# A change to a kernel

A Trainium2 kernel in Tile. Each change is traced through the code before it is run; then its result is given, and at the end why.

## The inputs

From the reference program:

~~~python
D_MODEL = 1024
BATCH = 1
SEQ = 512
DEPTH = 2
HEAD_DIM = 64
A_GROUPS = 4
A_WIDTH = A_GROUPS * HEAD_DIM
A_CHUNK = 128
B_HEADS = 4
B_WIDTH = B_HEADS * HEAD_DIM
RET_CHUNK = 128
ROPE_BASE = 10000.0
C_HEADS = 8
C_KV_HEADS = 2
C_WIDTH = C_HEADS * HEAD_DIM
C_KV_WIDTH = C_KV_HEADS * HEAD_DIM
CMP_BLOCK = 32
CMP_STRIDE = 16
SEL_BLOCK = 64
N_SEL = 8
WINDOW = 512
Q_BLOCK = 128
D_MIX = A_WIDTH + B_WIDTH + C_WIDTH
IN_COLS = 2 * A_WIDTH + 4 * B_WIDTH + C_WIDTH + 6 * C_KV_WIDTH + 3 * C_HEADS
D_FF = 2816
CONV_WIDTH = 3
DN_ALPHA = (2 * DEPTH) ** 0.25
DN_BETA = (8 * DEPTH) ** -0.25
LN_EPS = 1e-5
NEG = -1e30
BIG = 1e30
kernel_name = 'hymba_style_gmlp_retnet_nsa_deepnorm_block'
_first_inputs = setup_inputs
_narrow_inputs = setup_inputs
~~~

The reference program's inputs, by name, type and shape:

~~~text
x: float32 [1, 512, 1024]
c: float32 [1, 1024]
w_ada: float32 [2, 1024, 6144]
b_ada: float32 [2, 6144]
w_in: float32 [2, 1024, 2840]
a_ln_g: float32 [2, 4, 64]
a_ln_b: float32 [2, 4, 64]
a_ws: float32 [2, 4, 128, 128]
a_bs: float32 [2, 4, 128]
b_gn_g: float32 [2, 4, 64]
b_gn_b: float32 [2, 4, 64]
c_pos_k: float32 [2, 32, 64]
c_w1_k: float32 [2, 2048, 64]
c_w2_k: float32 [2, 64, 64]
c_pos_v: float32 [2, 32, 64]
c_w1_v: float32 [2, 2048, 64]
c_w2_v: float32 [2, 64, 64]
w_out: float32 [2, 1024, 1024]
ln1_g: float32 [2, 1024]
ln1_b: float32 [2, 1024]
w_up: float32 [2, 1024, 5632]
conv_w: float32 [2, 3, 5632]
conv_b: float32 [2, 5632]
w_down: float32 [2, 2816, 1024]
ln2_g: float32 [2, 1024]
ln2_b: float32 [2, 1024]
~~~

## The kernel

This version passes the check below. Parts that the changes do not touch are left out, as marked.

~~~python
import math
from contextlib import ExitStack
import numpy as np
import concourse.bass as bass
import concourse.tile as tile
from concourse import mybir
from concourse._compat import with_exitstack
F32 = mybir.dt.float32
F32R = mybir.dt.float32r
BF16 = mybir.dt.bfloat16
AF = mybir.ActivationFunctionType
OP = mybir.AluOpType
AX = mybir.AxisListType
P = 128
S = 512
D = 1024
NT = S // P
KD = D // P
L = 2
HD = 64
IN_COLS = 2840
DFF = 2816
NFF = DFF // P
EPS = 1e-5
ALPHA = (2 * L) ** 0.25
NEG = -1e30
NCMP = 31
PB = 5
C_ZA, C_QB, C_KB, C_VB, C_GB = 0, 512, 768, 1024, 1280
C_QC, C_KCM, C_VCM, C_KSL, C_VSL, C_KWN, C_VWN = 1536, 2048, 2176, 2304, 2432, 2560, 2688
_TABS = [("ident", P), ("cs", NT * 64), ("zx", 8), ("cdec", 2),
         ("m01", 32), ("gmask", P), ("vm", 2), ("cmask", P), ("mcmp", S)]
TAB = {}
# ... lines 34 to 37 left out
NTAB = _o
UNDO = [float(np.exp(-P * np.log1p(-np.exp2(-5.0 - h)))) for h in range(4)]
KTAB = TAB["cmask"][0]
def _tables():
    t = np.zeros((P, NTAB), np.float32)
    def put(name, a):
        a0, a1 = TAB[name]
        t[:, a0:a1] = np.asarray(a, np.float32).reshape(P, a1 - a0)
# ... lines 46 to 70 left out
class Weights:
    AHEAD = 2
    on_pool = ("rq", "rk", "rv", "rg", "wo")
    def __init__(self, nc, pool, jobs):
        self.nc, self.pool, self.jobs = nc, pool, jobs
        self.i = 0
        self.raw = {}
        self.parts = {}
        self.slots = {}
    def load(self, i):
        if i >= len(self.jobs) or i in self.raw or i in self.parts:
            return
        t = self.pool.tile([P, 1024], F32, tag="wraw", name="wraw", bufs=3)
        for view, src in self.jobs[i][2]:
            self.nc.sync.dma_start(view(t), src)
        self.raw[i] = t
    def split(self, i):
        if i >= len(self.jobs) or i in self.parts:
            return
        key, n, srcs = self.jobs[i]
        self.load(i)
        t = self.raw.pop(i)
        if n == "raw":
# ... lines 94 to 97 left out
        else:
            hi = self.pool.tile([P, 1024], F32R, tag="whi", name="whi", bufs=3)
            lo = self.pool.tile([P, 1024], F32R, tag="wlo", name="wlo", bufs=3)
# ... lines 101 to 109 left out
    def next(self, key, ahead=AHEAD, loads=3):
# ... lines 111 to 117 left out
        for j in range(i + 1, i + 1 + ahead):
            if j < len(self.jobs) and self.jobs[j][1] != "raw":
                for j2 in range(i + 1, j):
                    self.load(j2)
                self.split(j)
        for j in range(i + 1, i + 1 + loads - raw):
            self.load(j)
        return r
@with_exitstack
def tile_trunk(ctx, tc, I, tab, out, dbg=None, layers=L):
    nc = tc.nc
    V, A, G, T = nc.vector, nc.scalar, nc.gpsimd, nc.tensor
    const = ctx.enter_context(tc.tile_pool(name="const", bufs=1))
    wpool = ctx.enter_context(tc.tile_pool(name="w", bufs=2))
    pool = ctx.enter_context(tc.tile_pool(name="sb", bufs=1))
    psum = ctx.enter_context(tc.tile_pool(name="ps", bufs=8, space=bass.MemoryType.PSUM))
    def ps():
        return psum.tile([P, 512], F32, tag="ps", name="ps")
    def t2(dt=F32):
        return pool.tile([P, 512], dt, tag="t2", name="t2", bufs=4)
    def m4(name):
        return pool.tile([P, 1024], F32, tag="m4", name=name, bufs=5)
    def big(name, dt=F32):
        return pool.tile([P, 13 * P], dt, tag="big", name=name, bufs=4)
    def pt(dt=F32):
        return pool.tile([P, 512], dt, tag="p", name="pt", bufs=PB)
    def hA(name, dt=F32R):
        return pool.tile([P, 4, 512], dt, tag="hA", name=name, bufs=4)
    def hB(name, dt=F32R):
        return pool.tile([P, 4, 512], dt, tag="hB", name=name, bufs=4)
    def h4(name, dt=F32R):
        return pool.tile([P, 2, 512], dt, tag="h4", name=name, bufs=1)
    def load(dst, src):
        tc.keep_in_program_order(nc.sync.dma_start(dst, src))
    def show(name, ap):
        if dbg is not None and name in dbg:
            nc.sync.dma_start(dbg[name], ap)
    def mark(name):
        if dbg is not None and "_mark" in dbg:
            dbg["_mark"](nc, name)
    def sub(o, a, hi):
        V.tensor_tensor(o, a, hi.bitcast(F32), op=OP.subtract)
    jobs = []
    def in_src(l, c0, w):
        return I["w_in"][l].rearrange("(k p) n -> p k n", p=P)[:, :, c0:c0 + w]
    def job_cols(key, l, parts, k0=0, k1=KD):
        tot = sum(w for _, w in parts)
        kk = k1 - k0
        srcs = []
        off = 0
        for c0, w in parts:
            srcs.append((lambda t, off=off, w=w, tot=tot, kk=kk:
                         t[:, :kk * tot].rearrange("p (k n) -> p k n", k=kk)[:, :, off:off + w],
                         in_src(l, c0, w)[:, k0:k1, :]))
            off += w
        jobs.append((key, kk * tot, srcs))
    ADA_RUNS = {0: (0, D), 1: (3 * D, 4 * D), 2: (2 * D, 5 * D)}
    WO_EARLY = 1
    WO_ORDER = ([(cc, h) for h in range(2) for cc in range(WO_EARLY)] +
                [(cc, h) for cc in range(WO_EARLY, 4) for h in range(2)])
    ADA_AT = [n for n in range(4, 60) if n % 8 != 7]
    def ada_jobs(l, bank):
        wa = I["w_ada"][l].rearrange("(p k) n -> p k n", k=KD)
        return [(("ada", l, bank, k, h), "raw", [(lambda t: t[:, :D], wa[:, k, c0:c0 + D])])
                for k in range(KD) for h, c0 in enumerate(ADA_RUNS[bank])] + [None, None]
    def job_tm(key, l, parts):
        for h in range(2):
            job_cols(key + (h,), l, parts, 4 * h, 4 * h + 4)
    def job_rows(key, ap, r0, ncol, c0, nr):
        srcs = [(lambda t: t[:, :nr * ncol].rearrange("p (k n) -> p k n", k=nr),
                 ap[r0:r0 + nr * P, c0:c0 + ncol].rearrange("(k p) n -> p k n", p=P))]
        jobs.append((key, nr * ncol, srcs))
    VGK = ((0, 3), (3, 6), (6, 8))
# ... lines 191 to 226 left out
    cin = const.tile([P, KD], F32, name="cin")
    nc.sync.dma_start(cin, I["c"].rearrange("b (p k) -> p (b k)", k=KD))
    ce = const.tile([P, KD], F32, name="ce")
    A.activation(ce, cin, AF.Exp, scale=-1.0)
    V.tensor_scalar(ce, ce, 1.0, None, op0=OP.add)
    V.reciprocal(ce, ce)
    V.tensor_tensor(ce, ce, cin, op=OP.mult)
    tb = const.tile([P, KTAB], F32, name="tb")
    def tabv(name):
        a, b = TAB[name]
        return tb[:, a:b]
# ... lines 238 to 240 left out
    identb = const.tile([P, P], BF16, name="identb")
    cmaskb = const.tile([P, P], BF16, name="cmaskb")
    mcmpb = const.tile([P, S], BF16, name="mcmpb")
    mhalf = const.tile([P, 16], F32, name="mhalf")
    def tables():
        load(tb[:, P:], tab[:, P:KTAB])
        tm_, tm2 = t2()[:, :P], t2()
        load(tm_, tab[:, KTAB:KTAB + P])
        load(tm2, tab[:, KTAB + P:])
        G.tensor_copy(identb, ident)
        G.tensor_copy(cmaskb, tm_)
        G.tensor_copy(mcmpb, tm2)
        G.memset(mhalf, -0.5)
    ones = const.tile([P, 32], F32, name="ones")
    V.memset(ones, 1.0)
    ones_row = const.tile([1, P], F32, name="ones_row")
    V.memset(ones_row, 1.0)
    XA = const.tile([P, NT, D], F32, name="xa")
    X = [XA[:, t, :] for t in range(NT)]
    def bcast_row(dst, src):
        load(dst, src[None, :].to_broadcast([P, src.shape[0]]))
    def ada_bank(l, bank):
        pm = ps()
        bt = ada_bias(l, bank)
        for k in range(KD):
            for h in range(2):
                raw = ws.next(("ada", l, bank, k, h))
                for a2 in range(2):
                    a = 2 * h + a2
                    T.matmul(pm[32 * a:32 * a + 32, :], ce[:, k:k + 1].to_broadcast([P, 32]), raw[:, a2 * 512:(a2 + 1) * 512],
                             start=(k == 0), stop=(k == KD - 1), tile_position=(0, 32 * a))
                yield
        yield from ada_finish(l, bank, pm, bt)
    def ada_dve(l, bank):
# ... lines 275 to 288 left out
        for a in range(4):
            T.matmul(pm[32 * a:32 * a + 32, :], ones, accs[a // 2][:, (a % 2) * 512:(a % 2 + 1) * 512],
                     start=True, stop=True, tile_position=(0, 32 * a))
        yield
        yield from ada_finish(l, bank, pm, bt)
    def ada_bias(l, bank):
        bt = pool.tile([P, 512], F32, tag="adab", name="adab", bufs=1)
        for a in range(4):
            c0 = ADA_RUNS[bank][a // 2] + 512 * (a % 2)
            nc.gpsimd.dma_start(bt[32 * a:32 * a + 32, :], I["b_ada"][l][None, c0:c0 + 512].to_broadcast([32, 512]))
        return bt
    def ada_finish(l, bank, pm, bt):
        ms = pool.tile([P, 512], F32, tag="modg", name="modg", bufs=1) if bank == 2 else bt
        V.tensor_tensor(ms, pm, bt, op=OP.add)
        res = ms
        yield
        if bank != 2:
            pc = ps()
            for j in range(4):
                T.transpose(pc[:, j * P:(j + 1) * P], ms[:, j * P:(j + 1) * P], ident)
            res = pool.tile([P, 2, KD], F32, tag="modc", name="modc", bufs=3)
            V.tensor_copy(res.rearrange("p s (a j) -> p (s a) j", j=4),
                          pc.rearrange("p (j s x) -> p s j x", j=4, s=4)[:, :, :, 0])
            V.tensor_scalar(res[:, 1, :], res[:, 1, :], 1.0, None, op0=OP.add)
        ada_out[l, bank] = res
        yield
    ada_out = {}
    IN_HALVES = 4
    START_AT = 2
    SCALE_POOL = 0
    R_ENG = V
    FILL_RATE = 1.0
    N_ENG, N_ENG2 = V, V
    LAST = 4
    TC, TD, TE = 512, D, 512
    def ada_ahead(l):
        for bank in range(3):
            yield from ada_dve(l, bank)
    def run(g):
        for _ in g:
            pass
    def params(l):
        rows = t2()[:68, :P]
        for j, nm in enumerate(("ln1_g", "ln1_b", "ln2_g", "ln2_b")):
            nc.sync.dma_start(rows[8 * j:8 * j + 8, :], I[nm][l].rearrange("(k p) -> k p", p=P))
        for j, nm in enumerate(("c_pos_k", "c_pos_v")):
            nc.sync.dma_start(rows[32 + 16 * j:48 + 16 * j, :],
                              I[nm][l].rearrange("(m a) d -> m (a d)", a=2))
        nc.sync.dma_start(rows[64:68, :], I["a_bs"][l])
        cw = t2()[:44, :].rearrange("k (w p) -> k w p", w=4)
        nc.sync.dma_start(cw[:, 0:3, :], I["conv_w"][l].rearrange("w (k p) -> k w p", p=P))
        nc.sync.dma_start(cw[:, 3, :], I["conv_b"][l].rearrange("(k p) -> k p", p=P))
        pp = ps()
        T.transpose(pp[:, 0:68], rows, ident[:68, :68])
        for j in range(4):
            T.transpose(pp[:, 68 + 44 * j:112 + 44 * j], cw[:, j, :], ident[:44, :44])
        cols = pool.tile([P, 244], F32, tag="pcol", name="pcol", bufs=1)
        V.tensor_copy(cols, pp[:, :244])
        return dict(ln1g=cols[:, 0:8], ln1b=cols[:, 8:16], ln2g=cols[:, 16:24], ln2b=cols[:, 24:32],
                    pos=[cols[:, 32:48], cols[:, 48:64]], bs=cols[:, 64:68],
                    cw=cols[:, 68:244].rearrange("p (w k) -> p w k", w=4))
    def affine(mc, g=None, b=None):
        ab = pool.tile([P, 2, KD], F32, tag="ab", name="ab", bufs=1)
        if g is None:
            V.tensor_copy(ab[:, 0, :], mc[:, 1, :])
            V.tensor_copy(ab[:, 1, :], mc[:, 0, :])
        else:
            V.tensor_tensor(ab[:, 0, :], mc[:, 1, :], g, op=OP.mult)
            V.tensor_tensor(ab[:, 1, :], mc[:, 1, :], b, op=OP.mult)
            V.tensor_tensor(ab[:, 1, :], ab[:, 1, :], mc[:, 0, :], op=OP.add)
        return ab
    def to_h(t, src, ab, hh, hl):
        for q in range(2):
            pb = ps()
            for j in range(4):
                c = 4 * q + j
                T.transpose(pb[:, j * P:(j + 1) * P], src[:, c * P:(c + 1) * P], ident)
            h32 = t2()
            for j in range(4):
                c = 4 * q + j
                o, i = h32[:, j * P:(j + 1) * P], pb[:, j * P:(j + 1) * P]
                if j % 2:
                    A.activation(o, i, AF.Identity, bias=ab[:, 1, c:c + 1], scale=ab[:, 0, c:c + 1])
                else:
                    V.tensor_scalar(o, i, ab[:, 0, c:c + 1], ab[:, 1, c:c + 1], op0=OP.mult, op1=OP.add)
            hi = hh[q].rearrange("p j n -> p (j n)")[:, t * 512:(t + 1) * 512]
            A.copy(hi, h32)
            sub(hl[q].rearrange("p j n -> p (j n)")[:, t * 512:(t + 1) * 512], h32, hi)
    def mm3(o, lh, ll, rh, rl, first, last):
        T.matmul(o, lh, rh, start=first, stop=False)
        T.matmul(o, lh, rl, start=False, stop=False)
        T.matmul(o, ll, rh, start=False, stop=last)
    def hpart(h, k):
        return h[k // 4][:, k % 4, :]
    def htok(h, k, t0, t1):
        j = k % 4
        v = h[k // 4].rearrange("p j n -> p (j n)").rearrange("p (t j n) -> p t j n", t=NT, n=P)
        return v[:, t0, j, :] if t1 == t0 + 1 else v[:, t0:t1, j, :]
    def norm64(x, gt, bt_, eng):
        xg = x.rearrange("p (n d) -> p n d", d=HD)
        ng = 8
        st = pool.tile([P, 4, ng], F32, tag="nst", name="nst", bufs=2)
        V.reduce_sum(st[:, 0, :], xg, axis=AX.X)
        V.tensor_scalar(st[:, 1, :], st[:, 0, :], -1.0 / HD, None, op0=OP.mult)
        V.tensor_tensor(xg, xg, st[:, 1, :, None].to_broadcast([P, ng, HD]), op=OP.add)
        sq = t2()
        A.activation(sq, x, AF.Square)
        V.reduce_sum(st[:, 2, :], sq.rearrange("p (n d) -> p n d", d=HD), axis=AX.X)
        V.tensor_scalar(st[:, 2, :], st[:, 2, :], 1.0 / HD, EPS, op0=OP.mult, op1=OP.add)
        G.tensor_tensor(st[:, 3, :], st[:, 2, :], mhalf[:, :ng], op=OP.pow)
        V.tensor_tensor(xg, xg, st[:, 3, :, None].to_broadcast([P, ng, HD]), op=OP.mult)
        xn = x.rearrange("p (n f) -> p n f", f=256)
        eng.tensor_tensor(xn, xn, gt[:, None, :].to_broadcast([P, 2, 256]), op=OP.mult)
        eng.tensor_tensor(xn, xn, bt_[:, None, :].to_broadcast([P, 2, 256]), op=OP.add)
    def compress_load(l):
        w1 = []
        for nm in ("c_w1_k", "c_w1_v"):
            w = big("w1")[:, :1024].rearrange("p (m e) -> p m e", m=16)
            load(w, I[nm][l].rearrange("(m p) e -> p m e", p=P))
            w1.append(w)
        w2 = pool.tile([P, 2, 256], F32, tag="al", name="cw2", bufs=1)[:64, :, :P]
        load(w2[:, 0, 0:64], I["c_w2_k"][l])
        load(w2[:, 0, 64:128], I["c_w2_k"][l])
        load(w2[:, 1, 0:64], I["c_w2_v"][l])
        return w1, w2
    def compress_in(pk, pos):
        F = big("F")[:, :1024].rearrange("p (h g n m) -> p h g n m", h=2, g=2, n=32)
        for h in range(2):
            for g in range(2):
                for a in range(2):
                    src = pk[64 * g:64 * g + 64, :].rearrange("p (n m a) -> p a n m", n=32, a=2)[:, a]
                    V.tensor_tensor(F[64 * a:64 * a + 64, h, g], src,
                                    pos[64 * a:64 * a + 64, None, 8 * h:8 * h + 8].to_broadcast([64, 32, 8]),
                                    op=OP.add)
        return F
    def compress_mm(F, w1):
        pc = ps()
        for m in range(16):
            h = m // 8
            T.matmul(pc[:64, :62], w1[:, m, :], F[:, h, :, h:h + 31, m % 8], start=(m == 0), stop=(m == 15))
        return pc
    for l in range(layers):
        mark(f"{l}ada")
        if l == 0:
            hh = [hA("hh0"), hA("hh1")]
            hl = [hA("hl0"), hA("hl1")]
        else:
            hh, hl = nxt_h
        def hx(h, k, t0, t1):
            return htok(h, k, t0, t1) if l else hpart(h, k)[:, t0 * P:t1 * P]
        def fm(key, o, part=None, wt=None):
            wt = wt or ws.next(key)
            n0, n1 = (0, 512) if part is None else (256 * part, 256 * part + 256)
            for k in range(KD):
                c = slice(k * P, (k + 1) * P)
                oo = o[:, n0:n1].rearrange("p (t n) -> p t n", n=P) if l else o[:, n0:n1]
                mm3(oo, wt[0][:, c], wt[1][:, c], hx(hh, k, n0 // P, n1 // P), hx(hl, k, n0 // P, n1 // P),
                    k == 0 and n0 == 0, k == KD - 1 and n1 == 512)
            return wt
        def tm(wt, o, t, n, k0, k1, first, last):
            wh, wl = [w[:, :(k1 - k0) * n].rearrange("p (k n) -> p k n", n=n) for w in wt]
            for k in range(k0, k1):
                a, b = hx(hh, k, t, t + 1), hx(hl, k, t, t + 1)
                T.matmul(o, a, wh[:, k - k0, :], start=(first and k == 0), stop=False)
                T.matmul(o, a, wl[:, k - k0, :], start=False, stop=False)
                T.matmul(o, b, wh[:, k - k0, :], start=False, stop=(last and k == KD - 1))
        def tm_all(key, done):
            wts = []
            for tp in range(2):
                bank = ps()
                for h in range(2):
                    if not tp:
                        wts.append(ws.next(key + (h,)))
                    for s_ in range(2):
                        tm(wts[h], bank[:, s_ * 256:(s_ + 1) * 256], 2 * tp + s_, 256, 4 * h, 4 * h + 4,
                           s_ == 0, s_ == 1)
                        if h and s_:
                            done(tp, bank)
                        yield
        mark(f"{l}in")
        Q = [hB("q0"), hB("q1")] if l else None
        def put_q(r, pq):
            qa, qb = Q[0][:, r, :], Q[1][:, r, :]
            A.activation(qa[0:64], pq[0:64], AF.Copy, scale=HD ** -0.5)
            A.activation(qb[64:128], pq[64:128], AF.Copy, scale=HD ** -0.5)
            V.scalar_tensor_tensor(qa[64:128], pq[0:64], HD ** -0.5, qa[0:64].bitcast(F32),
                                   op0=OP.mult, op1=OP.subtract)
            V.scalar_tensor_tensor(qb[0:64], pq[64:128], HD ** -0.5, qb[64:128].bitcast(F32),
                                   op0=OP.mult, op1=OP.subtract)
        cmp_ps = []
        if l:
            par = next_par
            keys = [("kc", l), ("vc", l)] + [("q", l, r) for r in range(4)]
            banks, wts = [], []
            for j in range(IN_HALVES):
                if j == 2:
                    last_h()
                banks.append(ps())
                wts.append(fm(keys[j], banks[j], 0))
            if IN_HALVES <= 2:
                last_h()
            w1, w2 = compress_load(l)
            for j in range(6):
                if j < IN_HALVES:
                    fm(keys[j], banks[j], 1, wts[j])
                else:
                    banks.append(ps())
                    fm(keys[j], banks[j])
                if j < 2:
                    cmp_ps.append(compress_in(banks[j], par["pos"][j]))
                else:
                    put_q(j - 2, banks[j])
        else:
            ab = pool.tile([P, 2, KD], F32, tag="ab", name="ab", bufs=1)
            wa = I["w_ada"][0].rearrange("(p k) n -> p k n", k=KD)
            xv = I["x"][0].rearrange("(t p) d -> p t d", p=P)
            banks = [ps() for _ in range(6)]
            raws = {}
            def load_x(k):
                if k < KD:
                    c = slice(k * P, (k + 1) * P)
                    load(XA[:, :, c], xv[:, :, c])
            def load_a(k):
                if k < KD:
                    r = hB("a0", F32).rearrange("p a n -> p (a n)").rearrange("p (k s n) -> p k s n", k=KD, s=2)
                    for k0, k1 in ((0, 4), (4, 8)) if k == 0 else ((0, 8),):
                        for s_ in (1, 0):
                            load(r[:, k0:k1, s_, :], wa[:, k0:k1, s_ * D + k * P:s_ * D + (k + 1) * P])
                    raws[k] = r
            def start_acc(k):
                r = raws.pop(k)
                acc = pt()[:, :256].rearrange("p (s n) -> p s n", s=2)
                for k2 in range(KD):
                    if k2 == 0:
                        V.tensor_scalar(acc, r[:, 0], ce[:, 0:1], None, op0=OP.mult)
                    else:
                        V.scalar_tensor_tensor(acc, r[:, k2], ce[:, k2:k2 + 1], acc, op0=OP.mult, op1=OP.add)
                return acc
            def start_h(k, acc):
                pc = ps()
                for j, s_ in enumerate((1, 0)):
                    o = pc[:, j:j + 1]
                    T.matmul(o, (brow, brow2)[s_][:, k * P:(k + 1) * P], ones[0:1, 0:1], start=j == 0, stop=False)
                    if s_:
                        T.matmul(o, ones_row, ones[0:1, 0:1], start=False, stop=False)
                    T.matmul(o, acc[:, s_, :], ones[:, 0:1], start=False, stop=j == 1)
                V.tensor_copy(ab[:, :, k], pc[:, 0:2])
                h32 = t2()
                A.activation(h32, xT.pop(k), AF.Identity, bias=ab[:, 1, k:k + 1], scale=ab[:, 0, k:k + 1])
                A.copy(hpart(hh, k), h32)
                sub(hpart(hl, k), h32, hpart(hh, k))
            xT = {}
            def start_x(k):
                xT[k] = ps()
                for t in range(NT):
                    T.transpose(xT[k][:, t * P:(t + 1) * P], XA[:, t, k * P:(k + 1) * P], ident)
            load_a(0)
            load_x(0)
            brow = m4("brow")[0:1, :]
            brow2 = m4("brow")[0:1, :]
            load(brow, I["b_ada"][0][None, 0:D])
            load(brow2, I["b_ada"][0][None, D:2 * D])
            load_a(1)
            ws.load(0)
            load_x(1)
            load_a(2)
            ws.split(0)
            start_x(0)
            start_h(0, start_acc(0))
            for k in range(KD):
                if k + 1 < KD:
                    ws.load(k + 1)
                load_x(k + 2)
                load_a(k + 3)
                if k == KD - 2:
                    tables()
                wh, wl = ws.next(("s", k), 0, 0)
                if k + 1 < KD:
                    ws.split(k + 1)
                    acc = start_acc(k + 1)
                    start_x(k + 1)
                for j in range(6):
                    c = slice(j * P, (j + 1) * P)
                    mm3(banks[j], wh[:, c], wl[:, c], hpart(hh, k), hpart(hl, k), k == 0, k == KD - 1)
                    if j == START_AT and k + 1 < KD:
                        start_h(k + 1, acc)
            for t in range(NT):
                G.tensor_scalar(X[t], X[t], ALPHA, None, op0=OP.mult)
            par = params(l)
            w1, w2 = compress_load(l)
            for j in range(2):
                cmp_ps.append(compress_in(banks[4 + j], par["pos"][j]))
            Q = [hB("q0"), hB("q1")]
            for r in range(4):
                put_q(r, banks[r])
        PC, CS = [], []
        def cmp_scores(kc):
            for g in range(2):
                pc = ps()
                for r in range(4):
                    T.matmul(pc[32 * r:32 * r + 32, :], kc[:, g * 32:(g + 1) * 32], Q[g][:, r, :].bitcast(F32),
                             start=True, stop=True, tile_position=(0, 32 * r))
                CS.append(pool.tile([P, 512], F32, tag="yc", name="cs", bufs=2))
                V.tensor_tensor(CS[g], pc, mcmpb, op=OP.add)
        def cmp_softmax(tp):
            pc = ps()
            for ii in range(2):
                i = 2 * tp + ii
                for g in range(2):
                    T.transpose(pc[:, (2 * ii + g) * P:(2 * ii + g + 1) * P], CS[g][:, i * P:(i + 1) * P], ident)
            p = pt()
            p3 = p.rearrange("p (h n) -> p h n", n=32)
            s3 = pc.rearrange("p (h n) -> p h n", n=32)
            sm = pool.tile([P, 3, 16], F32, tag="csm", name="csm", bufs=2)
            V.reduce_max(sm[:, 0, :], s3, axis=AX.X, negate=True)
            V.tensor_tensor(p3, s3, sm[:, 0, :, None].to_broadcast([P, 16, 32]), op=OP.add)
            A.activation(p, p, AF.Exp)
            V.reduce_sum(sm[:, 1, :], p3, axis=AX.X)
            V.reciprocal(sm[:, 1, :], sm[:, 1, :])
            V.tensor_tensor(sm[:, 2, :].rearrange("p (i h) -> p i h", i=2),
                            sm[:, 1, :].rearrange("p (i h) -> p i h", i=2),
                            gates[:, 2 * tp:2 * tp + 2, :].rearrange("p i (h b) -> p i h b", b=3)[:, :, :, 0],
                            op=OP.mult)
            V.tensor_tensor(p3, p3, sm[:, 2, :, None].to_broadcast([P, 16, 32]), op=OP.mult)
            if tp == 0:
                V.tensor_tensor(p3[:, :8], p3[:, :8], tabv("m01")[:, None, :].to_broadcast([P, 8, 32]), op=OP.mult)
            return p
        def cmp_transpose(tp, p):
            if not PC:
                PC.extend(pool.tile([P, 512], F32, tag="pcT", name="pcT", bufs=2) for _ in range(2))
            pT = ps()
            for ii in range(2):
                for g in range(2):
                    T.transpose(pT[:, (2 * g + ii) * P:(2 * g + ii + 1) * P],
                                p[:, (2 * ii + g) * P:(2 * ii + g + 1) * P], ident)
            for g in range(2):
                A.copy(PC[g][:, tp * 256:(tp + 1) * 256], pT[:, g * 256:(g + 1) * 256])
        U, Vv = m4("U"), m4("Vv")
        for j, (nm, dst) in enumerate((("za0", U), ("za1", Vv))):
            run(tm_all((nm, l), lambda tp, pz, dst=dst: A.activation(
                dst[:, tp * 512:(tp + 1) * 512], pz, AF.Gelu_apprx_tanh)))
            if j == 0:
                hid = t2()[:64, :256].rearrange("p (g r n) -> p g r n", g=2, r=4)
                hk = pool.tile([64, 2, 32], F32, tag="hk", name="hk", bufs=1)
                G.memset(hid, 0.0)
                G.memset(hk, 0.0)
                pc = compress_mm(cmp_ps[0], w1[0])
                A.activation(hk[:, :, 0:31], pc[:64, :62].rearrange("p (g n) -> p g n", g=2), AF.Gelu_apprx_tanh)
                pc = compress_mm(cmp_ps[1], w1[1])
                for g in range(2):
                    A.activation(hid[:, g, :, 0:31],
                                 pc[:64, None, g * 31:(g + 1) * 31].to_broadcast([64, 4, 31]), AF.Gelu_apprx_tanh)
                pc = ps()
                T.matmul(pc[:, 0:64], w2[:, 0, :], hk.rearrange("p g n -> p (g n)"), start=True, stop=True)
                for g in range(2):
                    T.matmul(pc[:, 64 + 64 * g:128 + 64 * g], hid[:, g].rearrange("p r n -> p (r n)"),
                             w2[:, 1, 0:64], start=True, stop=True)
                kc = pool.tile([P, 64], F32, tag="kc", name="kc", bufs=1)
                A.copy(kc, pc[:, 0:64])
                vcs = pool.tile([P, 2, 2, HD], F32, tag="vcs", name="vcs", bufs=1)
                for g in range(2):
                    for s in range(2):
                        V.tensor_scalar(vcs[:, g, s, :], pc[:, 64 + 64 * g:128 + 64 * g],
                                        tabv("vm")[:, s:s + 1], None, op0=OP.mult)
                cmp_scores(kc)
        show(f"u{l}", U)
        VS = h4("vs", F32).rearrange("p b (t n) -> p b t n", t=NT)
        gates = pool.tile([P, NT, 24], F32, tag="gates", name="gates", bufs=1)
        pv = [ps() for _ in range(NT)]
        for k0, k1 in VGK:
            wt = ws.next(("vg", l, k0))
            for t in range(NT):
                tm(wt, pv[t][:, :280], t, 280, k0, k1, True, True)
        for t in range(NT):
            A.copy(VS[:, :, t, :], pv[t][:, :256].rearrange("p (b n) -> p b n", b=2))
            A.activation(gates[:, t, :], pv[t][:, 256:280], AF.Exp, scale=-1.0)
        gf = gates.rearrange("p t n -> p (t n)")
        V.tensor_scalar(gf, gf, 1.0, None, op0=OP.add)
        V.reciprocal(gf, gf)
        def gmlp():
            al = pool.tile([P, 2, 256], F32, tag="al", name="al", bufs=1)
            bcast_row(al[:, 0, :], I["a_ln_g"][l].rearrange("g d -> (g d)"))
            bcast_row(al[:, 1, :], I["a_ln_b"][l].rearrange("g d -> (g d)"))
            aw = t2()
            nc.sync.dma_start(aw.rearrange("p (g s) -> p g s", g=4), I["a_ws"][l].rearrange("g t s -> t g s"))
            for hf in range(2):
                norm64(Vv[:, hf * 512:(hf + 1) * 512], al[:, 0, :], al[:, 1, :], N_ENG)
                yield
            pw = ps()
            for g in range(4):
                T.transpose(pw[:, g * P:(g + 1) * P], aw[:, g * P:(g + 1) * P], ident)
            wT = t2()
            V.tensor_tensor(wT.rearrange("p (g t) -> p g t", g=4), pw.rearrange("p (g t) -> p g t", g=4),
                            tabv("gmask")[:, None, :].to_broadcast([P, 4, P]), op=OP.mult)
            yield
            uv = U.rearrange("p (c g d) -> p g c d", c=NT, g=4)
            vv = Vv.rearrange("p (c g d) -> p g c d", c=NT, g=4)
            for g in range(4):
                po = ps()
                T.matmul(po[:, :256].rearrange("p (c d) -> p c d", c=NT), wT[:, g * P:(g + 1) * P], vv[:, g],
                         start=True, stop=True)
                V.scalar_tensor_tensor(uv[:, g], po[:, :256].rearrange("p (c d) -> p c d", c=NT),
                                       par["bs"][:, g:g + 1], uv[:, g], op0=OP.add, op1=OP.mult)
                yield
        KH = hB("kh")
        KL = hB("kl")
        gm = gmlp()
        next(gm)
        cmp_p = [cmp_softmax(0)]
        next(gm)
        cmp_p.append(cmp_softmax(1))
        for b in range(2):
            pk = ps()
            fm(("k", l, b), pk)
            for g in range(2):
                rs = slice(64 * g, 64 * g + 64)
                ro = slice(64 - 64 * g, 128 - 64 * g)
                A.copy(KH[rs, 2 * b + g, :], pk[rs])
                A.copy(KH[ro, 2 * b + g, :], pk[rs])
                for r_ in (rs, ro):
                    sub(KL[r_, 2 * b + g, :], pk[rs], KH[rs, 2 * b + g, :])
            cmp_transpose(b, cmp_p[b])
            next(gm)
        run(gm)
        RB = {}
        def retention():
            bl = pool.tile([P, 2, 256], F32, tag="al", name="bl", bufs=1)
            bcast_row(bl[:, 0, :], I["b_gn_g"][l].rearrange("g d -> (g d)"))
            bcast_row(bl[:, 1, :], I["b_gn_b"][l].rearrange("g d -> (g d)"))
            R = [m4("rot").rearrange("p (c n) -> p c n", c=NT) for _ in range(2)]
            def rotate(pz, dst, c, zx):
                x = pz.rearrange("p (h s f) -> p h s f", h=4, s=2)
                t = t2()
                ta = t[:, :256].rearrange("p (h s f) -> p h s f", h=4, s=2)
                tb_ = t[:, 256:].rearrange("p (h s f) -> p h s f", h=4, s=2)
                cosb = cs[:, c, 0, None, :].to_broadcast([P, 4, 32])
                sinb = cs[:, c, 1, None, :].to_broadcast([P, 4, 32])
                V.tensor_tensor(ta[:, :, 0, :], x[:, :, 0, :], cosb, op=OP.mult)
                V.tensor_tensor(ta[:, :, 1, :], x[:, :, 0, :], sinb, op=OP.mult)
                V.tensor_tensor(tb_[:, :, 0, :], x[:, :, 1, :], sinb, op=OP.mult)
                V.tensor_tensor(tb_[:, :, 1, :], x[:, :, 1, :], cosb, op=OP.mult)
                d = dst.rearrange("p (h s f) -> p h s f", h=4, s=2)
                R_ENG.tensor_tensor(d[:, :, 0, :], ta[:, :, 0, :], tb_[:, :, 0, :], op=OP.subtract)
                R_ENG.tensor_tensor(d[:, :, 1, :], ta[:, :, 1, :], tb_[:, :, 1, :], op=OP.add)
                dh = dst.rearrange("p (h d) -> p h d", h=4)
                G.tensor_tensor(dh, dh, zx[:, :, None].to_broadcast([P, 4, HD]), op=OP.mult)
            zx = tabv("zx")
            for j, nm in enumerate(("rq", "rk")):
                def put(tp, pz, j=j):
                    for s in range(2):
                        rotate(pz[:, s * 256:(s + 1) * 256], R[j][:, 2 * tp + s, :], 2 * tp + s,
                               zx[:, 4 * j:4 * j + 4])
                yield from tm_all((nm, l), put)
            vb, gb = m4("vb"), m4("gb")
            yield from tm_all(("rv", l), lambda tp, pz: A.copy(vb[:, tp * 512:(tp + 1) * 512], pz))
            def put_g(tp, pz):
                d = gb[:, tp * 512:(tp + 1) * 512]
                A.activation(d, pz, AF.Exp, scale=-1.0)
                V.tensor_scalar(d, d, 1.0, None, op0=OP.add)
                V.reciprocal(d, d)
                V.tensor_tensor(d, d, pz, op=OP.mult)
# ... lines 750 to 752 left out
            st = pool.tile([P, 4, HD], F32, tag="state", name="state", bufs=1)
            G.memset(st, 0.0)
            cdec = tabv("cdec")
            for c in range(NT):
                vbc = vb[:, c * 256:(c + 1) * 256]
                pT = ps()
                for j in range(2):
                    for pr in range(2):
                        T.transpose(pT[:, (2 * j + pr) * P:(2 * j + pr + 1) * P],
                                    R[j][:, c, pr * P:(pr + 1) * P], ident)
                qkT = t2()
                A.copy(qkT, pT)
                yield
                sT = t2()
                sT4 = sT.rearrange("p (h n) -> p h n", h=4)
                for e in range(2):
                    pS = ps()
                    rs = slice(64 * e, 64 * e + 64)
                    for pr in range(2):
                        T.matmul(pS[:, pr * P:(pr + 1) * P], qkT[rs, (2 + pr) * P:(3 + pr) * P],
                                 qkT[rs, pr * P:(pr + 1) * P], start=True, stop=True)
                    for pr in range(2):
                        V.scalar_tensor_tensor(sT4[:, 2 * pr + e], pS[:, pr * P:(pr + 1) * P], UNDO[2 * pr + e],
                                               tabv("gmask"), op0=OP.mult, op1=OP.mult)
                if c < NT - 1:
                    pk = ps()
                    for h in range(4):
                        rs = slice(64 * (h % 2), 64 * (h % 2) + 64)
                        T.matmul(pk[rs, (h // 2) * HD:(h // 2 + 1) * HD], R[1][:, c, h * HD:(h + 1) * HD],
                                 vbc[:, h * HD:(h + 1) * HD], start=True, stop=True)
                yield
                po = ps()
                for h in range(4):
                    oo = po[:, h * HD:(h + 1) * HD]
                    T.matmul(oo, sT[:, h * P:(h + 1) * P], vbc[:, h * HD:(h + 1) * HD],
                             start=True, stop=(c == 0))
                    if c:
                        T.matmul(oo, qkT[:, (h // 2) * P:(h // 2 + 1) * P], st[:, h, :],
                                 start=False, stop=True)
                A.copy(o[:, c * 256:(c + 1) * 256], po[:, :256])
                if c < NT - 1:
# ... lines 794 to 809 left out
        YC = {}
        def scores(hp, b, i):
# ... lines 812 to 818 left out
            for e in range(2):
                qs = Q[g][:, 2 * (hp % 2) + e, i * P:(i + 1) * P]
                T.matmul(o[e], qs, KH[:, 2 * b + g, :n], start=True, stop=False)
                T.matmul(o[e], qs, KL[:, 2 * b + g, :n], start=False, stop=False)
                T.matmul(o[e][:, i * P:n], identb, cmaskb, start=False, stop=True)
            sm = pool.tile([P, 4, 2], F32, tag="sm", name="sm", bufs=4)
            if i <= 1:
                V.reduce_max(sm[:, 0, :], bank.rearrange("p (e n) -> p e n", e=2)[:, :, :n], axis=AX.X, negate=True)
            else:
                for e in range(2):
                    V.reduce_max(sm[:, 0, e:e + 1], o[e], axis=AX.X, negate=True)
            pp = [pt(), pt()]
            for e in range(2):
                A.activation(pp[e][:, :n], o[e], AF.Exp, bias=sm[:, 0, e:e + 1], accum_out=sm[:, 1, e:e + 1])
            V.reciprocal(sm[:, 2, :], sm[:, 1, :])
            for e in range(2):
                c = 3 * (2 * hp + e) + 1 + b
                if e < SCALE_POOL:
                    G.scalar_tensor_tensor(pp[e][:, :n], pp[e][:, :n], sm[:, 2, e:e + 1],
                                           gates[:, i, c:c + 1].to_broadcast([P, n]), op0=OP.mult, op1=OP.mult)
                else:
                    V.tensor_scalar(pp[e][:, :n], pp[e][:, :n], sm[:, 2, e:e + 1], gates[:, i, c:c + 1],
                                    op0=OP.mult, op1=OP.mult)
            return pp
        def scores0(hp):
            g = hp // 2
            bank = ps()
            for e in range(2):
                o = bank[:, e * 256:(e + 1) * 256].rearrange("p (b n) -> p b n", b=2)
                qs = Q[g][:, 2 * (hp % 2) + e, :P]
                T.matmul(o, qs, KH[:, g::2, :P], start=True, stop=False)
                T.matmul(o, qs, KL[:, g::2, :P], start=False, stop=False)
                T.matmul(o, identb, cmaskb[:, None, :].to_broadcast([P, 2, P]), start=False, stop=True)
            sm = pool.tile([P, 4, 2], F32, tag="sm", name="sm", bufs=4).rearrange("p (a c) b -> p a (c b)", a=2)
            b4 = bank.rearrange("p (j n) -> p j n", j=4)
            V.reduce_max(sm[:, 0, :], b4, axis=AX.X, negate=True)
            pp = pt().rearrange("p (j n) -> p j n", j=4)
            for j in range(4):
# ... lines 857 to 863 left out
        def transposes(i, pp, PT):
            for e in range(2):
                pb = ps()
                for j in range(i + 1):
                    T.transpose(pb[:, j * P:(j + 1) * P], pp[e][:, j * P:(j + 1) * P], ident)
                A.copy(PT[e][:, i:i + 3 * i + 1:3, :], pb[:, :(i + 1) * P].rearrange("p (j q) -> p j q", q=P))
        def pv_mm(hp, b, PT, po):
            g = hp // 2
            for j in range(NT):
                for e in range(2):
                    T.matmul(po[64 * e:64 * e + 64, j * P:], VS[:, b, j, 64 * g:64 * g + 64],
                             PT[e][:, 4 * j:4 * j + NT - j, :].rearrange("p a q -> p (a q)"),
                             start=(b == 0 and j == 0), stop=False, tile_position=(0, 64 * e))
            if b == 0:
                return
            rs = slice(64 * (hp % 2), 64 * (hp % 2) + 64)
            for e in range(2):
                T.matmul(po[64 * e:64 * e + 64, :], vcs[rs, g, e, :], PC[g][rs], start=False, stop=True,
                         tile_position=(64 * (hp % 2), 64 * e))
            YC[hp] = pool.tile([P, 512], F32, tag="yc", name="yc", bufs=2)
            A.copy(YC[hp], po)
        def attention():
            units = [(hp, b, i) for hp in range(4) for b in range(2) for i in range(NT)]
            LOOK = 2
            pend = {}
            PT = po = None
            for u, (hp, b, i) in enumerate(units):
# ... lines 891 to 897 left out
                if i == 0:
                    PT = [big("pT").rearrange("p (a q) -> p a q", q=P) for _ in range(2)]
# ... lines 900 to 932 left out
        def pair_slots(*tags):
            tg = iter(tags)
            shape = {"big": ([P, 13 * P], 4), "m4": ([P, 1024], 5)}
            def one():
                t = next(tg)
                return pool.tile(shape[t][0], F32R, tag=t, name="wx", bufs=shape[t][1])[:, :1024]
            return lambda: (one(), one())
# ... lines 940 to 942 left out
        wo = {}
        def wo_mm(cc, t, po, k0=0, k1=8, first=True, last=True):
            sl = slice(t * P, (t + 1) * P)
            for k in range(k0, k1):
                wh, wl = wo[cc, k // 4]
                mm3(po, hpart(yh, k)[:, sl], hpart(yl, k)[:, sl], wh[:, k % 4, :], wl[:, k % 4, :],
                    first and k == 0, last and k == 7)
        def wo_get(cc, hf, ahead=Weights.AHEAD):
            wo[cc, hf] = [w.rearrange("p (k n) -> p k n", k=4) for w in ws.next(("wo", l, cc, hf), ahead)]
        yh = yl = None
        def put_y(c, src):
            q, j = divmod(c, 4)
            A.copy(yh[q][:, j, :], src)
            sub(yl[q][:, j, :], src, yh[q][:, j, :])
# ... lines 957 to 985 left out
        def rows(l, goff, gname, bname, scale):
            gr = m4("grow")
            for a in range(2):
                G.partition_broadcast(gr[:, a * 512:(a + 1) * 512],
                                      ada_out[l, 2][32 * (goff + a):32 * (goff + a) + 1, :], channels=P)
            lg_, lb_ = m4("lg"), m4("lb")
            bcast_row(lg_, I[gname][l])
            bcast_row(lb_, I[bname][l])
            if scale != 1.0:
                for r in (lg_, lb_):
                    tc.keep_in_program_order(G.tensor_scalar(r, r, scale, None, op0=OP.mult))
            return gr, lg_, lb_
        def gains(t, lgr, lbr):
            tc.keep_in_program_order(G.tensor_tensor(X[t], X[t], lgr, op=OP.mult))
            G.tensor_tensor(X[t], X[t], lbr, op=OP.add)
        def resid(t, c0, n, o, gr, eng):
            tmp = t2()[:, :n]
            V.tensor_tensor(tmp, o, gr[:, c0:c0 + n], op=OP.mult)
            eng.tensor_tensor(X[t][:, c0:c0 + n], X[t][:, c0:c0 + n], tmp, op=OP.add)
        def stats(t, st, nst):
            mv = pool.tile([P, 4], F32, tag="mv", name="mv", bufs=4)
            V.bn_aggr(mv[:, 0:2], st[:, :nst, :])
            G.tensor_scalar(mv[:, 2:3], mv[:, 1:2], EPS, None, op0=OP.add)
            G.tensor_tensor(mv[:, 3:4], mv[:, 2:3], mhalf[:, 0:1], op=OP.pow)
            return mv
        def normalize(t, mv):
            V.tensor_scalar(X[t], X[t], mv[:, 0:1], mv[:, 3:4], op0=OP.subtract, op1=OP.mult)
# ... lines 1013 to 1017 left out
        bst = [pool.tile([P, 4, 6], F32, tag="bst", name="bst", bufs=4) for _ in range(NT)]
        for cc in range(WO_EARLY):
            wo_get(cc, 1)
            c = slice(cc * 256, (cc + 1) * 256)
            for tp in range(2):
                po = wo_ps.pop((cc, tp))
                for s_ in range(2):
                    wo_mm(cc, 2 * tp + s_, po[:, s_ * 256:(s_ + 1) * 256], 4, 8, False, s_ == 1)
                tmp = t2().rearrange("p (s n) -> p s n", s=2)
                V.tensor_tensor(tmp, po.rearrange("p (s n) -> p s n", s=2),
                                gr[:, None, c].to_broadcast([P, 2, 256]), op=OP.mult)
                xs = XA[:, 2 * tp:2 * tp + 2, c]
                G.tensor_tensor(xs, xs, tmp, op=OP.add)
# ... lines 1031 to 1055 left out
        GT = [hA(f"g{q}", F32) for q in range(4)]
        def gsl(ct):
            if ct < 16:
                return GT[ct // 4][:, ct % 4, :]
            return GX[(ct - 16) // 3][:, (ct - 16) % 3, :]
        GX = []
# ... lines 1062 to 1084 left out
        for ct in range(NFF):
# ... lines 1086 to 1089 left out
            for b in range(2):
                pa = pas[b]
                a = t2()
                cx = b * NFF + ct
                A.activation(a, pa, AF.Identity, bias=cwc[:, 3, cx:cx + 1], scale=cwc[:, 2, cx:cx + 1])
# ... lines 1095 to 1109 left out
        bst = [pool.tile([P, 4, 6], F32, tag="bst", name="bst", bufs=4) for _ in range(NT)]
        for ct in range(NFF - LAST, NFF):
            def slot():
                t = hB("wx").rearrange("p (h a) n -> p h (a n)", h=2)
                return t[:, 0, :], t[:, 1, :]
            ws.slots["dn", l, ct] = slot
        gtail = []
        def gsplit(ct):
            if ct <= NFF - LAST:
                gh, gl = pt(F32R), pt(F32R)
            else:
                if not gtail:
                    gtail.extend(big("gt", F32R)[:, :1536].rearrange("p (a n) -> p a n", a=3) for _ in range(2))
                gh, gl = [g[:, ct - (NFF - LAST) - 1, :] for g in gtail]
            A.copy(gh, gsl(ct))
            sub(gl, gsl(ct), gh)
            return gh, gl
        gs = {0: gsplit(0)}
        def down(t, half, ct, gp, wt, a=0, b=512):
            sl = slice(t * P, (t + 1) * P)
            wh, wl = [w[:, half * 512 + a:half * 512 + b] for w in wt]
            mm3(pd[t][half][:, a:b], gp[0][:, sl], gp[1][:, sl], wh, wl, ct == 0, ct == NFF - 1)
# ... lines 1132 to 1144 left out
        def finish(t, mv):
            to_h(t, X[t], ab, *nxt_h)
        def norm_act(t, mv, c0, c1):
            nb = pool.tile([P, 2], F32, tag="nb", name="nb", bufs=2)
            G.tensor_tensor(nb[:, 0:1], mv[:, 0:1], mv[:, 3:4], op=OP.mult)
            G.tensor_scalar(nb[:, 1:2], nb[:, 0:1], -1.0, None, op0=OP.mult)
            A.activation(X[t][:, c0:c1], X[t][:, c0:c1], AF.Identity, bias=nb[:, 1:2], scale=mv[:, 3:4])
        def row_op(eng, t, row, op, c0, c1):
            tc.keep_in_program_order(eng.tensor_tensor(X[t][:, c0:c1], X[t][:, c0:c1], row[:, c0:c1], op=op))
        def put(t, c0, c1):
            nc.sync.dma_start(out[0, t * P:(t + 1) * P, c0:c1], X[t][:, c0:c1])
# ... lines 1156 to 1201 left out
            def last_h(done=finish, gains=gains, lgr=lgr, lbr=lbr):
                done(NT - 1, None)
                for t in range(NT):
                    gains(t, lgr, lbr)
_INS = ['x', 'c', 'w_ada', 'b_ada', 'w_in', 'a_ln_g', 'a_ln_b', 'a_ws', 'a_bs', 'b_gn_g', 'b_gn_b',
        'c_pos_k', 'c_w1_k', 'c_w2_k', 'c_pos_v', 'c_w1_v', 'c_w2_v', 'w_out', 'ln1_g', 'ln1_b',
        'w_up', 'conv_w', 'conv_b', 'w_down', 'ln2_g', 'ln2_b']
_OUTS = [((1, S, D), 'float32')]
def kernel(**inputs):
# ... lines 1211 to 1214 left out
    for name in _INS:
        a = np.ascontiguousarray(inputs[name])
        arrays[f"in_{name}_dram"] = a
        ins[name] = nc.dram_tensor(f"in_{name}_dram", a.shape, mybir.dt.from_np(a.dtype), kind="ExternalInput").ap()
    tabs = _tables()
    arrays["in_tables_dram"] = tabs
    tab = nc.dram_tensor("in_tables_dram", tabs.shape, F32, kind="ExternalInput").ap()
    shape, dtype = _OUTS[0]
    out = nc.dram_tensor("out_0_dram", shape, mybir.dt.from_np(np.dtype(dtype)), kind="ExternalOutput").ap()
    with tile.TileContext(nc, schedule_with_timeline_sim=True) as tc:
        tile_trunk(tc, ins, tab, out)
    r = _run(nc, [arrays], core_ids=[0])
    return r.results[0]["out_0_dram"]
~~~

## The check

Each version is built for the chip and then run in the instruction-level simulator with its race detector on. The run must end, and the outputs must be finite and agree with the reference within bounds. A version can fail by a data race, a semaphore race, a deadlock, NaN or inf, wrong values, a read of memory that it has not written, or a refusal by the build. The simulator fills memory that was never written with NaN and refuses most reads of bytes that still belong to an earlier tile. Tile gives a tile its slot at its first write; tiles of one tag take their slots in the order in which the code first writes them, while other ready work may be reordered; a deadlock over slots is found when the kernel is built.

## Change 1, to the kernel above

~~~diff
--- before.py
+++ after.py
@@ -406,10 +406,10 @@
             w = big("w1")[:, :1024].rearrange("p (m e) -> p m e", m=16)
             load(w, I[nm][l].rearrange("(m p) e -> p m e", p=P))
             w1.append(w)
-        w2 = pool.tile([P, 2, 256], F32, tag="al", name="cw2", bufs=1)[:64, :, :P]
-        load(w2[:, 0, 0:64], I["c_w2_k"][l])
-        load(w2[:, 0, 64:128], I["c_w2_k"][l])
-        load(w2[:, 1, 0:64], I["c_w2_v"][l])
+        w2 = pool.tile([P, 2, 256], F32, tag="al", name="cw2", bufs=1)[:, 0, :P]
+        load(w2[0:64, 0:64], I["c_w2_k"][l])
+        load(w2[0:64, 64:128], I["c_w2_k"][l])
+        load(w2[64:128, 0:64], I["c_w2_v"][l])
         return w1, w2
     def compress_in(pk, pos):
         F = big("F")[:, :1024].rearrange("p (h g n m) -> p h g n m", h=2, g=2, n=32)
@@ -425,7 +425,9 @@
         pc = ps()
         for m in range(16):
             h = m // 8
-            T.matmul(pc[:64, :62], w1[:, m, :], F[:, h, :, h:h + 31, m % 8], start=(m == 0), stop=(m == 15))
+            for j in range(2):
+                T.matmul(pc[64 * j:64 * j + 64, :62], w1[j][:, m, :], F[j][:, h, :, h:h + 31, m % 8],
+                         start=(m == 0), stop=(m == 15), tile_position=(0, 64 * j))
         return pc
     for l in range(layers):
         mark(f"{l}ada")
@@ -628,27 +630,26 @@
             run(tm_all((nm, l), lambda tp, pz, dst=dst: A.activation(
                 dst[:, tp * 512:(tp + 1) * 512], pz, AF.Gelu_apprx_tanh)))
             if j == 0:
-                hid = t2()[:64, :256].rearrange("p (g r n) -> p g r n", g=2, r=4)
+                hid = t2()[64:128, :256].rearrange("p (g r n) -> p g r n", g=2, r=4)
                 hk = pool.tile([64, 2, 32], F32, tag="hk", name="hk", bufs=1)
                 G.memset(hid, 0.0)
                 G.memset(hk, 0.0)
-                pc = compress_mm(cmp_ps[0], w1[0])
+                pc = compress_mm(cmp_ps, w1)
                 A.activation(hk[:, :, 0:31], pc[:64, :62].rearrange("p (g n) -> p g n", g=2), AF.Gelu_apprx_tanh)
-                pc = compress_mm(cmp_ps[1], w1[1])
                 for g in range(2):
                     A.activation(hid[:, g, :, 0:31],
-                                 pc[:64, None, g * 31:(g + 1) * 31].to_broadcast([64, 4, 31]), AF.Gelu_apprx_tanh)
-                pc = ps()
-                T.matmul(pc[:, 0:64], w2[:, 0, :], hk.rearrange("p g n -> p (g n)"), start=True, stop=True)
+                                 pc[64:128, None, g * 31:(g + 1) * 31].to_broadcast([64, 4, 31]), AF.Gelu_apprx_tanh)
+                pc, pv = ps(), ps()
+                T.matmul(pc[:, 0:64], w2[0:64, :], hk.rearrange("p g n -> p (g n)"), start=True, stop=True)
                 for g in range(2):
-                    T.matmul(pc[:, 64 + 64 * g:128 + 64 * g], hid[:, g].rearrange("p r n -> p (r n)"),
-                             w2[:, 1, 0:64], start=True, stop=True)
+                    T.matmul(pv[:, 64 * g:64 * g + 64], hid[:, g].rearrange("p r n -> p (r n)"),
+                             w2[64:128, 0:64], start=True, stop=True, tile_position=(64, 0))
                 kc = pool.tile([P, 64], F32, tag="kc", name="kc", bufs=1)
                 A.copy(kc, pc[:, 0:64])
                 vcs = pool.tile([P, 2, 2, HD], F32, tag="vcs", name="vcs", bufs=1)
                 for g in range(2):
                     for s in range(2):
-                        V.tensor_scalar(vcs[:, g, s, :], pc[:, 64 + 64 * g:128 + 64 * g],
+                        V.tensor_scalar(vcs[:, g, s, :], pv[:, 64 * g:64 * g + 64],
                                         tabv("vm")[:, s:s + 1], None, op0=OP.mult)
                 cmp_scores(kc)
         show(f"u{l}", U)
~~~

### Trace

1. The diff, hunk by hunk.
- Hunk 1, `compress_load`: `w2` becomes `[:, 0, :P]` of the tag "al" tile, shape [128, 128]. `c_w2_k` goes to partitions 0-63 (columns 0-63 and 64-127), `c_w2_v` to partitions 64-127, columns 0-63.
- Hunk 2, `compress_mm`: one "ps" tile takes both groups. j=0 writes partitions 0-63, j=1 partitions 64-127, columns 0-61, interleaved per m, with `tile_position=(0, 64 * j)`.
- Hunk 3: `hid` moves to partitions 64-127 of a "t2" tile. One `compress_mm` call replaces two. The value activations read `pc[64:128]`. The second stage takes two "ps" tiles, `pc` and `pv`; the value matmuls use `w2[64:128, 0:64]` and `tile_position=(64, 0)`. The `vcs` ops read `pv`.

2. Is every byte of `w2` that is read also written? The key matmul reads `w2[0:64, :]`, 64 partitions by 128 columns, covered by the two `c_w2_k` loads. The value matmuls read `w2[64:128, 0:64]`, covered by the third load. Partitions 64-127, columns 64-127 are never written, and no printed line reads them. The destination shapes are [64, 64] each, as before. The tile shape [P, 2, 256] and `bufs=1` are unchanged, so the slot handed on to `al` and `bl` is unchanged.

3. Do the arguments of `compress_mm(cmp_ps, w1)` index correctly? `F[j]` is `cmp_ps[j]`, appended as j=0 ("kc") and j=1 ("vc") in the l=1 branch and from `banks[4 + j]` in the l=0 branch. `w1[j]` follows `("c_w1_k", "c_w1_v")`. `w1[j][:, m, :]` is [128, 64], since 1024/16 = 64, so M=64. The moving operand has 2×31 = 62 columns. At m=0, h=0, n runs 0..30; at m=8, h=1, n runs 1..31; at m=15, `m % 8` = 7. All lie within n=32, m=8, which `compress_in` writes in full.

4. Do the two interleaved groups in one bank clear each other's bits? The Trainium skill, "PSUM — Partial Sum Buffer", states that a first matmul clears the written-bits of the whole bank only on the 32-partition quadrants it writes, and that groups in different quadrants are independent. It warns against two open groups in the same bank and quadrant.
- m=0, j=0: `start=True` clears quadrants 0-1 and writes partitions 0-63.
- m=0, j=1: `start=True` clears quadrants 2-3; the bits of group 0 stay set.
- m=1 and m=8: both j have `start=False` and add onto their own partitions.
- m=15: both close with `stop=True`.
Each group sums 16 terms as before. Both matmuls use K=128 from partition 0, row tile 0, and differ only in column tile. The same page allows different column tiles into disjoint partitions of one bank at once. The output start 64 equals the column position 64.

5. Can the four "big" tiles be live together? Both `w1` tiles and both `F` tiles are now read in the same loop, needing 4 slots, and `big` has `bufs=4`. The write order is w1_k, w1_v, F_k, F_v, unchanged by the diff. In the old code these four were also all written before the first `compress_mm`: `compress_in` runs ahead of the `za0` loop in program order. The new requirement is strict: the matmul at m=0, j=1 needs F_v before w1_k can be released at m=15. Earlier "big" tiles (`pT`, `wx` and `gt` among them) belong to the previous layer. The printed readers of `pT` and `gt` (`pv_mm`, `down` and the `sub` in `gsplit`) do not depend on the compress stage. The lines that consume the "big" `wx` slots are left out. Four slots meet four tiles.

6. Does `hid` line up with its source and its partner? `G.memset(hid, 0.0)` writes partitions 64-127, columns 0-255, in SBUF, legal for GpSimd. The activation reads `pc[64:128, None, g * 31:(g + 1) * 31]` and writes `hid[:, g, :, 0:31]` on the same partitions; g=0 reads columns 0-30 and g=1 columns 31-61, all written by group j=1. Column n=31 of each r keeps its zero. Both readers of this bank are on ScalarE, so no second engine meets it there, and Tile makes them follow the matmuls at m=15.

7. Is the second stage legal? The key matmul has `w2[0:64, :]` and `hk` both from partition 0, K=64, M=128, N=64, into `pc[:, 0:64]`. The value matmuls have lhsT `hid[:, g]` as [64, 128] from partition 64 and rhs `w2[64:128, 0:64]` from partition 64. The Trainium skill, "TensorE: Matmul & The Clock Gate", requires the tile row to match the start partition of the operands and the column to match the output start: (64, 0) does both. Key and value matmuls now sit in different row tiles of one tiling mode, which must not write one bank quadrant unordered. `pc, pv = ps(), ps()` gives each its own tile, and both are live, so the banks differ. The two value matmuls share row tile 64 and `pv`. At g=1, `start=True` clears bits but not the data of columns 0-63, and nothing accumulates afterwards.

8. Do the readers see written data? `A.copy(kc, pc[:, 0:64])` reads exactly the key output. The `vcs` ops read `pv[:, 0:64]` and `pv[:, 64:128]` on 128 partitions, written at g=0 and g=1. Each has one PSUM input, and the scalar `tabv("vm")` is in SBUF. ScalarE now reads `pc` alone and VectorE `pv` alone.

9. Does the name `pv` clash? The later `pv = [ps() for _ in range(NT)]` rebinds it after the `vcs` ops are traced, inside the same layer body. At j=1 of the `za` loop the block is skipped. For l=1 the old list is overwritten before any printed use.

10. Does the "ps" count change? Old: two compress tiles plus one, 3 allocations. New: one plus two, also 3. `pc` is released after `A.copy(kc, ...)` and `pv` after four VectorE ops, neither needing a later "ps" tile. `cmp_scores` takes 2 more. With `bufs=8`, the earlier `banks` are released by `put_q` and `compress_in`, which precede. The one removed block, the second `compress_mm` call, carried only the dependencies on w1_v and F_v, which the merged loop now holds.

11. Weighing. The loads cover all reads, the tile positions match their operands, the slot counts suffice, and the arithmetic per output is unchanged. The riskiest new access is the interleaved accumulation into one bank, where the j=1 `start` could disturb group 0. It is closed by `pc[64 * j:64 * j + 64, :62]`, which keeps the groups in quadrants 0-1 and 2-3. The row-tile conflict is closed by `pc, pv = ps(), ps()`. The version is expected to pass.

Verdict before the run: it passes the check (chance of passing: 88 in 100).

### Result

The version passed the check.

## Why change 1 passed

A near version failed with a data race:

~~~text
PsumBankConflict: PSUM bank conflict (core 0): PE WRITE(ps_787) and the earlier PE WRITE(ps_787) both use PSUM bank 4, partitions 0-31, and nothing orders them: the earlier instruction is PE instruction #350 and engine PE is only synchronized with PE instructions through #349. PSUM collision: two Tensor Engine matmuls from different row tiles (stationary operands at SBUF partitions 0 and 64, tiling mode 64x128) write the same PSUM bank quadrant (partitions 0-127 and 0-127) without ordering. The PE array runs different row tiles of one tiling mode concurrently; on trn2 this is NRT error 1004 (PSUM_COLLISION) at 4 or more fp32 columns per matmul and silently wrong sums at 1-2 columns.
[cut]
~~~

From that version to this one:

~~~diff
--- before.py
+++ after.py
@@ -640,8 +640,8 @@
                     A.activation(hid[:, g, :, 0:31],
                                  pc[64:128, None, g * 31:(g + 1) * 31].to_broadcast([64, 4, 31]), AF.Gelu_apprx_tanh)
-                pc = ps()
+                pc, pv = ps(), ps()
                 T.matmul(pc[:, 0:64], w2[0:64, :], hk.rearrange("p g n -> p (g n)"), start=True, stop=True)
                 for g in range(2):
-                    T.matmul(pc[:, 64 + 64 * g:128 + 64 * g], hid[:, g].rearrange("p r n -> p (r n)"),
+                    T.matmul(pv[:, 64 * g:64 * g + 64], hid[:, g].rearrange("p r n -> p (r n)"),
                              w2[64:128, 0:64], start=True, stop=True, tile_position=(64, 0))
                 kc = pool.tile([P, 64], F32, tag="kc", name="kc", bufs=1)
@@ -650,5 +650,5 @@
                 for g in range(2):
                     for s in range(2):
-                        V.tensor_scalar(vcs[:, g, s, :], pc[:, 64 + 64 * g:128 + 64 * g],
+                        V.tensor_scalar(vcs[:, g, s, :], pv[:, 64 * g:64 * g + 64],
                                         tabv("vm")[:, s:s + 1], None, op0=OP.mult)
                 cmp_scores(kc)
~~~

The riskiest place is the second compress stage. The change moves `hid` and `c_w2_v` to partitions 64-127, so the value matmuls run in row tile 64 (`tile_position=(64, 0)`) while the key matmul on `w2[0:64, :]` stays in row tile 0. Both write all 128 output partitions.

The rule comes from the Trainium skill, "PSUM — Partial Sum Buffer", and the message repeats it: matmuls from different row tiles of one tiling mode must not write one bank quadrant unordered. `pc, pv = ps(), ps()` satisfies it, since two live tiles get different banks.

The near version kept `pc = ps()`. The message reports two PE writes to `ps_787`, bank 4, with stationary operands at partitions 0 and 64. Its printed part gives no source lines; #350 is likely the key matmul into `pc[:, 0:64]`, and the later write likely the g=0 value matmul into `pc[:, 64:128]`. Disjoint columns did not help. At 64 columns the message puts this at error 1004 on trn2 (not run on a chip).

The kernel before the change also used one tile, protected because all operands started at partition 0, one row tile.

The interleaved groups in `compress_mm` share row tile 0 and write quadrants 0-1 and 2-3, which the same page allows.

The trace in hindsight. The forecast was right. Step 7 decided it: it saw key and value matmuls in different row tiles and closed the conflict with `pc, pv = ps(), ps()`, the line the near version lacked. Step 11 ranked the interleaved accumulation as riskiest; the near run shows the row-tile pair as the one that broke. Step 5 rested on left-out lines for the consumers of the "big" `wx` slots; the successful build settles that four slots suffice. The pass confirms step 4's independent quadrants in the simulator only.

To carry over. When a change moves a matmul's operands to another start partition (a new row tile), check every neighbouring matmul that writes the same PSUM tile: different row tiles of one tiling mode over the same output quadrants need separate tiles or something that orders them, even with disjoint columns.
